# A change to a kernel

A Trainium2 kernel in raw Bass. Each change is traced through the code before it is run; then its result is given, and at the end why.

## The inputs

From the reference program:

~~~python
D_MODEL = 1024
BATCH = 1
SEQ = 256
DEPTH = 2
N_HEADS = 8
N_KV_HEADS = 2
HEAD_DIM = 64
ATTN_WIDTH = N_HEADS * HEAD_DIM
KV_WIDTH = N_KV_HEADS * HEAD_DIM
WINDOW = 128
BLOCK = 128
ROPE_DIM = HEAD_DIM // 4
ROPE_THETA = 500000.0
CONV_WIDTH = D_MODEL - ATTN_WIDTH
CONV_K = 3
MIX_WIDTH = ATTN_WIDTH + CONV_WIDTH
IN_WIDTH = ATTN_WIDTH + 2 * KV_WIDTH + 3 * CONV_WIDTH
SPLITS = (ATTN_WIDTH, ATTN_WIDTH + KV_WIDTH, ATTN_WIDTH + 2 * KV_WIDTH,
          ATTN_WIDTH + 2 * KV_WIDTH + CONV_WIDTH, ATTN_WIDTH + 2 * KV_WIDTH + 2 * CONV_WIDTH)
N_EXPERT_GROUPS = 4
EXPERTS_PER_GROUP = 8
N_EXPERTS = N_EXPERT_GROUPS * EXPERTS_PER_GROUP
TOP_K = 2
D_EXPERT = 512
MOE_BLOCK = 256
EPS = 1e-6
NEG_INF = -1e30
HEAD_DIM_2 = 128
ATTN_WIDTH_2 = N_HEADS * HEAD_DIM_2
IDX_HEADS = 16
IDX_DIM = 64
TOPK_MAX = 256
Q_BLOCK = 128
D_RNN = 1408
RNN_BLOCKS = 16
RNN_BLOCK_DIM = D_RNN // RNN_BLOCKS
CONV_WIDTH_2 = 4
LRU_C = 8.0
ROPE_THETA_2 = 10000.0
NORM_EPS = 1e-6
def setup_inputs(seed=0):
    out = dict(first_inputs(seed))
    for name, value in second_inputs(seed + 1).items():
        if name != "x":
            out[name + "_2"] = value
    return out
def setup_inputs(seed=0):
    import zlib
    import numpy as np
    out = dict(_drawn_inputs(seed))
    spreads = {}
    factors = {'attn_sink': 8.0,
     'norm_conv_out': 3.192,
     'b_router_group': 6.436,
     'b_router_expert': 4.127,
     'norm_g_2': 2.76,
     'conv_b_2': 3.291,
     'b_rg_2': 8.0,
     'b_ig_2': 8.0,
     'final_g_2': 2.78}
    for name, (base, spread) in spreads.items():
        noise = np.random.default_rng([zlib.crc32(name.encode()), seed]).standard_normal(out[name].shape)
        drawn = base * np.exp(spread * noise) if base else spread * noise
        out[name] = __import__('jax').numpy.asarray(drawn.astype(out[name].dtype))
    for name, factor in factors.items():
        out[name] = (out[name] * factor).astype(out[name].dtype)
    return out
~~~

## The kernel

This version passes the check below. Parts that the changes do not touch are left out, as marked.

~~~python
from contextlib import ExitStack
import numpy as np
import concourse.bass as bass
from concourse import mybir
F32 = mybir.dt.float32
I32 = mybir.dt.int32
ALU = mybir.AluOpType
ACT = mybir.ActivationFunctionType
AX = mybir.AxisListType
P = 128
SEQ = 256
NT = SEQ // P
D = 1024
KD = D // P
DEPTH = 2
EPS = 1e-6
NEG = -1e30
TAKEN = -3e38
HEADS = 8
HD1 = 64
KVH = 2
QW = HEADS * HD1
KVW = KVH * HD1
CW = D - QW
IN1 = QW + 2 * KVW + 3 * CW
ROT1 = 8
GROUPS = 4
PER_GROUP = 8
NE = GROUPS * PER_GROUP
DE = 512
FE = DE // P
SLOTS = 64
ROUNDS = SEQ // SLOTS
ROUTER_W = GROUPS + NE
HD2 = 128
AW2 = HEADS * HD2
IH = 16
ID = 64
TOPK = min(256, SEQ // 4)
RNN = 1408
RT = RNN // P
RB = 16
RBD = RNN // RB
LRU_C = 8.0
# ... lines 45 to 50 left out
MB2 = MA2 + D
IN2 = MB2 + D
BETWEEN = 2 * DEPTH
SECOND = BETWEEN + 1
FINAL = SECOND + DEPTH
RING = 6
SLOT_F = 4096
BANKS = 8
MOE_BANKS = 4
BLOCK_PAIRS = [(j, i) for j in range(RT) for i in range(RT)
               if i * P < -(-(j + 1) * P // RBD) * RBD and (i + 1) * P > (j * P // RBD) * RBD]
NBP = len(BLOCK_PAIRS)
COLS = {}
# ... lines 64 to 68 left out
NCOLS = _at
NROPE1 = NT * (HEADS + KVH) * ROT1
INV2 = HD2 // 2 + ID // 2
TWO_PI_PARTS = (6.28125, 0.0019340515136718750, 1.2556659146999e-6)
ROUNDER = 12582912.0
BESIDE_HEAD = [[("u", 1), ("gc", 2)], [("u", 2)], [("gc", 3)], [("u", 3), ("gb", 0)], [("gb", 1), ("gb", 2)], [("gb", 3)],
               [("out1", 0)], [("out1", 1)]]
OUT1 = [(0, 0, 1), (0, 1, 1), (0, 0, 0), (0, 1, 0), (1, 0, 1), (1, 0, 0), (1, 1, 1), (1, 1, 0)]
def psum_tiles():
    names = []
    for layer in range(DEPTH):
        names += [("hT", 2 * layer, j) for j in range(4)]
        names += [("q", layer, t) for t in range(NT)] + [("kv", layer, t) for t in range(NT)]
        names += [("gc", layer, j) for j in range(2)]
# ... lines 83 to 93 left out
    for layer in range(DEPTH):
# ... lines 95 to 114 left out
TILE = psum_tiles()
assert len(TILE) == max(TILE.values()) + 1
class Steps:
    def __init__(self, eng, own, base=None):
        self.eng, self.own, self.base, self.n, self.last = eng, own, base or {}, {}, None
    def value(self, sem):
        n = self.n.get(sem.name, 0)
        return self.base[sem.name] + n if sem.name in self.base else n
    def __call__(self, ins, sem=None):
        sem = sem or self.own
        ins.then_inc(sem, 1)
        self.n[sem.name] = self.n.get(sem.name, 0) + 1
        self.last = (sem, self.value(sem))
    def marks(self, ins, sem, value):
        ins.then_inc(sem, 1)
        self.last = (sem, value)
    def settle(self):
        if self.last is not None:
            self.eng.wait_ge(*self.last)
def program(nc, x_in, cols_in, rows_in, rope1_in, gains_in, router_in, w_in, w_out, w_gate, w_up, w_down,
            positions, w_in2, w_lru, w_oa, w_or, w_o, out, upto=99):
    with ExitStack() as ctx:
        def sem(name):
            return ctx.enter_context(nc.semaphore(name))
        ring = ctx.enter_context(nc.sbuf_tensor("ring", [P, RING, SLOT_F], F32))
        x = ctx.enter_context(nc.sbuf_tensor("x", [P, NT, D], F32))
        h = ctx.enter_context(nc.sbuf_tensor("h", [P, NT, D], F32))
        hT = ctx.enter_context(nc.sbuf_tensor("hT", [P, KD, SEQ], F32))
        ident = ctx.enter_context(nc.sbuf_tensor("ident", [P, P], F32))
        ones = ctx.enter_context(nc.sbuf_tensor("ones", [P, P], F32))
        zeros = ctx.enter_context(nc.sbuf_tensor("zeros", [P, P], F32))
        before = ctx.enter_context(nc.sbuf_tensor("before", [P, P], F32))
        iota_i = ctx.enter_context(nc.sbuf_tensor("iota_i", [P, SLOTS], I32))
        iota_f = ctx.enter_context(nc.sbuf_tensor("iota_f", [P, SLOTS], F32))
        cols = ctx.enter_context(nc.sbuf_tensor("cols", [P, DEPTH, NCOLS], F32))
        rows = ctx.enter_context(nc.sbuf_tensor("rows", [P, DEPTH * (ROUTER_W + HEADS) + INV2], F32))
        gain = ctx.enter_context(nc.sbuf_tensor("gain", [P, D], F32))
        ang = ctx.enter_context(nc.sbuf_tensor("ang", [P, NT, INV2], F32))
        cos2 = ctx.enter_context(nc.sbuf_tensor("cos2", [P, NT, INV2], F32))
        sin2 = ctx.enter_context(nc.sbuf_tensor("sin2", [P, NT, INV2], F32))
        pos_i = ctx.enter_context(nc.sbuf_tensor("pos_i", [P, NT], I32))
        pos_f = ctx.enter_context(nc.sbuf_tensor("pos_f", [P, NT], F32))
        decay = ctx.enter_context(nc.sbuf_tensor("decay", [P, DEPTH, RT], F32))
        lam_t = ctx.enter_context(nc.sbuf_tensor("lam_t", [P, 4, DEPTH, RT], F32))
        power = ctx.enter_context(nc.sbuf_tensor("power", [P, 4], F32))
        stat = ctx.enter_context(nc.sbuf_tensor("stat", [P, 64], F32))
        small = ctx.enter_context(nc.sbuf_tensor("small", [P, 15, NT, NE], F32))
        causal = ctx.enter_context(nc.sbuf_tensor("causal", [P, 3 * P], F32))
        top8 = ctx.enter_context(nc.sbuf_tensor("top8", [P, 16], F32))
        trips_i = ctx.enter_context(nc.sbuf_tensor("trips_i", [P, 2], I32))
        WORK = 18240
        work = ctx.enter_context(nc.sbuf_tensor("work", [P, WORK], F32))
        top = {}
        def carve(phase, *shape):
            n = int(np.prod(shape))
            at = top.get(phase, 0)
            top[phase] = at + n
            assert top[phase] <= WORK, (phase, top[phase])
            v = work[:, at:at + n]
            if len(shape) == 2:
                v = v.rearrange("p (a b) -> p a b", a=shape[0])
            if len(shape) == 3:
                v = v.rearrange("p (a b c) -> p a b c", a=shape[0], b=shape[1])
            return v
        window = carve("keep1", NT, SEQ)
        cos1 = carve("keep1", NROPE1)
        sin1 = carve("keep1", NROPE1)
        w_router = carve("keep1", KD, P)
        top["mix1"] = top["moe"] = top["keep1"]
        qkv = carve("mix1", NT, QW + 2 * KVW)
        kswap = carve("mix1", NT, KVW)
# ... lines 186 to 192 left out
        yc_t = carve("mix1", SEQ)
        yT = carve("mix1", KD, SEQ)
        sq = carve("mix1", KD, SEQ)
        s1 = carve("mix1", 2, NT, SEQ)
        pT1 = carve("mix1", 2, NT, SEQ)
        xg = carve("moe", 2 * KD, 2 * SLOTS)
        pick = carve("moe", NT, PER_GROUP, SLOTS)
        wpick = carve("moe", NT, PER_GROUP, SLOTS)
        comb = carve("moe", 2, SEQ)
        silu_g = carve("moe", 2, DE)
        hid = carve("moe", 2, DE)
        hidT = carve("moe", 2, FE * P)
        ysb = carve("moe", 2, D)
        assert top["moe"] <= WORK - D
        gain_second = work[:, WORK - D:]
        def gathered(b, half):
            return xg[:, b * KD + half * KD // 2:b * KD + (half + 1) * KD // 2].rearrange("p a b -> p (a b)")
        xr = carve("b2", RT, SEQ + TAPS2 - 1)
        xc = carve("b2", RT, SEQ)
        ra = carve("b2", RT, SEQ)
        ui = carve("b2", RT, SEQ)
        qT = carve("b2", HEADS, SEQ)
        kT = carve("b2", HEADS, SEQ)
        roped_at = top["b2"]
        roped = carve("b2", 4, 512)
        bias2 = carve("b2", 3 * P)
        iw = carve("b2", NT, IH)
        top["idx"] = roped_at
        relu = carve("idx", 2, 512)
        wk = carve("idx", 2, 3 * P)
        top["att"] = 0
        s2 = carve("att", 2, 3 * P)
        pT2 = carve("att", 2, 3 * P)
        assert top["att"] <= RT * (SEQ + 3)
        tanh_a = xr.rearrange("p a b -> p (a b)")[:, 0:RT * SEQ].rearrange("p (a b) -> p a b", a=RT)
        merged = xc.rearrange("p a b -> p (a b)")[:, 0:KD * SEQ].rearrange("p (a b) -> p a b", a=KD)
        ra_words, ui_words = (z.rearrange("p a b -> p (a b)") for z in (ra, ui))
        iqT = ra_words[:, 0:IH // 2 * SEQ].rearrange("p (a b) -> p a b", a=IH // 2)
# ... lines 231 to 234 left out
        banks = [ctx.enter_context(nc.psum_tensor(f"bank{b}", [P, 512], F32)) for b in range(BANKS)]
# ... lines 236 to 241 left out
        gain_second_loaded = sem("gain_second_loaded")
        router_loaded = sem("router_loaded")
        masks_ready = sem("masks_ready")
        own_dve = sem("dve_steps")
# ... lines 246 to 250 left out
        h_ready = sem("h_ready")
# ... lines 252 to 262 left out
        tables2_ready = sem("tables2_ready")
        lam_in = sem("lam_in")
        lam_exp = sem("lam_exp")
        decay_ready = sem("decay_ready")
        out_stored = sem("out_stored")
        SEGS = ["mix0", "moe0", "mix1", "moe1", "b2"]
        w_loaded = {s: [sem(f"w_loaded_{s}_{k}") for k in range(RING)] for s in SEGS}
        moe = [{n: sem(f"moe{l}_{n}") for n in ["picked", "wpicked", "full4", "full5", "full6", "full7", "read4", "read5",
                                                "read6", "read7", "silu", "scattered", "dve", "act", "x_ready"]}
               for l in range(DEPTH)]
        roped2 = sem("roped2")
        conv2_done = sem("conv2_done")
        tanh_ready = sem("tanh_ready")
# ... lines 276 to 287 left out
        def bank(name):
            return banks[TILE[name] % BANKS]
        def uses(name):
            return TILE[name] // BANKS + 1
        def full(eng, name):
            eng.wait_ge(psum_full[TILE[name] % BANKS], uses(name))
        def emptied(eng, name):
            eng.wait_ge(psum_read[TILE[name] % BANKS], uses(name))
        def col(layer, name, k, rows_=slice(0, P)):
            a, n = COLS[name]
            return cols[rows_, layer, a + k:a + k + 1]
        SINK0 = DEPTH * ROUTER_W
        INV0 = SINK0 + DEPTH * HEADS
        def mixer_piece(j):
            return (j + RING - 1) % RING
        def mixer_count(j):
            return 32 if j == RING else 16
        MIX_PIECES = [("in", 0, QW), ("in", QW, 2 * KVW), ("in", QW + 2 * KVW + CW, CW),
                      ("in", QW + 2 * KVW + 2 * CW, CW), ("in", QW + 2 * KVW, CW), ("out", 0, 512), ("out", 512, 512)]
        MIX_LAST = [("q", 1), ("kv", 1), ("gc", 3), ("u", 3), ("gb", 3), ("out1", 3), ("out1", 7)]
# ... lines 308 to 319 left out
        B2_LAST = ([("xr", 1), ("xr", 3), ("xr", 5)] + [("rope", c) for c in (1, 3, 5, 7, 9, 11, 13)]
                   + [("v", 1), ("v", 3)] + [("gates", RT - 1)] * 2 + [("gr", 1), ("gr", 3), ("gr", 5), ("ga", 3), ("ga", 7)]
                   + [("mb", 3), ("mb", 1), ("mb", 3), ("mb", 7), ("mb", 5), ("mb", 7),
                      ("ma", 3), ("ma", 3), ("ma", 7), ("ma", 7), ("out2", 1), ("out2", 3)])
        PXR, PROPE, PV, PLRU, PGR, PGA, PMB, PMA, PO = 0, 3, 10, 12, 14, 17, 19, 25, 29
        def piece(slot, k, n):
            return ring[:, slot, 0:k * n].rearrange("p (k n) -> p k n", k=k)
        T_COMB, T_GU, T_NEXT, T_HID, T_OUT, PAIR_TILES = 0, 1, 3, 5, 6, 8
        MOE_TILES = 4 * PAIR_TILES
        PER_BANK = MOE_TILES // MOE_BANKS
        def pair_last(p, idx):
            return PAIR_TILES * p + (T_GU, T_GU, T_GU + 1, T_GU + 1, T_OUT + 1, T_OUT + 1)[idx]
        block = ctx.enter_context(nc.Block())
        @block.sync
        def _(sp):
            for t in range(NT):
                sp.dma_start(x[:, t], x_in[t * P:(t + 1) * P]).then_inc(x_loaded[t], 16)
            for dst, src in ((rows[:], rows_in), (cols[:], cols_in), (pos_i[:], positions)):
                sp.dma_start(dst, src).then_inc(consts_loaded, 16)
            def left_by_experts(layer, slot):
                m = pair_last(3, slot)
                sp.wait_ge(moe[layer][f"full{4 + m % 4}"], last_turn * PER_BANK + (m // 4 + 1))
            def mixer(layer):
                for j, (kind, c0, n) in enumerate(MIX_PIECES):
                    slot = mixer_piece(j)
                    if j == RING:
                        full(sp, ("q", layer, 1))
                    elif layer > 0:
                        left_by_experts(layer - 1, slot)
                    src = (w_in if kind == "in" else w_out)[layer].rearrange("(k p) n -> p k n", p=P)
                    sp.dma_start(piece(slot, KD, n), src[:, :, c0:c0 + n]).then_inc(w_loaded[f"mix{layer}"][slot], 16)
            def expert_piece(layer, e0, p, idx):
                e = e0 + (2 * p + (idx % 2 if idx >= 4 else idx // 2))
                if idx >= 4:
                    src = w_down[layer].rearrange("e (k p) n -> e p k n", p=P)
                    dst = piece(idx, FE, D)
                else:
                    src = (w_gate if idx % 2 == 0 else w_up)[layer].rearrange("e (k p) n -> e p k n", p=P)
                    dst = piece(idx, KD, DE)
                sp.dma_start(dst, src[e]).then_inc(w_loaded[f"moe{layer}"][idx], 16)
            def experts(layer):
                for p in range(4):
                    for idx in range(6):
                        if p == 0:
                            nm, last = MIX_LAST[idx + 1]
                            full(sp, (nm, layer, last))
                        else:
                            m = pair_last(p - 1, idx)
                            sp.wait_ge(moe[layer][f"full{4 + m % 4}"], m // 4 + 1)
                        expert_piece(layer, 0, p, idx)
                sp.wait_ge(trips_ready, layer + 1)
                last = sp.value_load(trips_i[0:1, 1:2], min_val=GROUPS - 1, max_val=GROUPS * ROUNDS - 1)
                with sp.Fori(0, last) as i:
                    g = ((i + 1) % GROUPS) * PER_GROUP
                    for p in range(4):
                        for idx in range(6):
                            m = pair_last((p - 1) % 4, idx)
                            sp.wait_ge(moe[layer][f"full{4 + m % 4}"],
                                       i * PER_BANK + (m // 4 + 1 + (PER_BANK if p > 0 else 0)))
                            expert_piece(layer, g, p, idx)
                return last
            last_turn = None
            for layer in range(DEPTH):
                mixer(layer)
                last_turn = experts(layer)
            for layer in range(DEPTH):
                for j, (kind, c0, n) in enumerate(B2_PIECES):
                    at = layer * NB2 + j
                    slot = at % RING
                    if at < RING:
                        left_by_experts(DEPTH - 1, slot)
                    else:
                        nm, last = B2_LAST[(at - RING) % NB2]
                        full(sp, (nm, (at - RING) // NB2, last))
                    if kind == "lru":
                        dst, src = ring[:, slot, 0:n], w_lru[layer, c0]
                    elif kind == "or":
                        dst = piece(slot, RT, n)
                        src = w_or[layer].rearrange("(k p) n -> p k n", p=P)[:, :, c0:c0 + n]
                    else:
                        w = {"in": w_in2, "oa": w_oa, "o": w_o}[kind]
                        dst = piece(slot, KD, n)
                        src = w[layer].rearrange("(k p) n -> p k n", p=P)[:, :, c0:c0 + n]
                    sp.dma_start(dst, src).then_inc(w_loaded["b2"][slot], 16)
            for t in range(NT):
                sp.wait_ge(h_ready, NT * FINAL + t + 1)
                sp.dma_start(out[t * P:(t + 1) * P], h[:, t]).then_inc(out_stored, 16)
            sp.wait_ge(out_stored, 16 * NT)
        @block.gpsimd
        def _(pool):
            S = Steps(pool, own_pool)
# ... lines 411 to 429 left out
            pool.dma_start(w_router[:, :, 0:ROUTER_W],
                           router_in[0].rearrange("(k p) n -> p k n", p=P)).then_inc(router_loaded, 16)
            def inverse_root(src, dst, n):
                pool.tensor_tensor(dst, src, power[:, 0:n], ALU.pow).then_inc(rstd_ready, 1)
            def inverse_rms(stage):
                for t in range(NT):
                    pool.wait_ge(mean_ready, NT * stage + t + 1)
                    inverse_root(stat[:, 2 + t:3 + t], stat[:, 4 + t:5 + t], 1)
# ... lines 438 to 464 left out
        def _(act):
            S = Steps(act, own_act)
            def load_gain(stage):
                if stage > 0:
                    act.wait_ge(h_ready, 2 * stage)
                act.dma_start(gain[:], gains_in[stage]).then_inc(gain_loaded, 16)
            def square(stage, t):
                S(act.activation(h[:, t], x[:, t], ACT.Square, accum_out=stat[:, t:t + 1]), sumsq_ready)
            def even_hT(stage):
                for j in (0, 2):
                    full(act, ("hT", stage, j))
                    act.copy(hT[:, 2 * j:2 * j + 2].rearrange("p a b -> p (a b)"), bank(("hT", stage, j))[:]
                             ).then_inc(psum_read[TILE[("hT", stage, j)] % BANKS], 1)
            def empty(name, dst, src, func=ACT.Copy, **kw):
                full(act, name)
                act.activation(dst, src, func, **kw).then_inc(psum_read[TILE[name] % BANKS], 1)
            load_gain(0)
            act.dma_start(cos1, rope1_in[:, 0]).then_inc(rope1_loaded, 16)
# ... lines 483 to 486 left out
            def second_block_tables():
                act.wait_ge(consts_loaded, 48)
                act.wait_ge(lam_in, 1)
                act.activation(lam_t[:, 1], lam_t[:, 0], ACT.Exp, scale=-1.0).then_inc(lam_exp, 1)
                act.wait_ge(angles_ready, 1)
                S(act.activation(sin2[:], sin2[:], ACT.Sin))
                S(act.activation(cos2[:], cos2[:], ACT.Sin), tables2_ready)
            for layer in range(DEPTH):
                if layer > 0:
                    for t in range(NT):
                        act.wait_ge(moe[layer - 1]["x_ready"], t + 1)
                        square(2 * layer, t)
                even_hT(2 * layer)
# ... lines 500 to 506 left out
                def gate_tile(nm, j):
                    if nm in ("gc", "gb"):
                        empty((nm, layer, j), (gc if nm == "gc" else gb)[:, j], bank((nm, layer, j))[:, 0:SEQ])
# ... lines 510 to 515 left out
                def exponentials(hh):
                    act.wait_ge(negmax, layer * HEADS + hh + 1)
                    st = stat[:, 16 + 8 * (hh % 2):24 + 8 * (hh % 2)]
                    for qb in range(NT):
                        S(act.activation(s1[:, hh % 2, qb], s1[:, hh % 2, qb], ACT.Exp, bias=st[:, 2 + qb:3 + qb],
                                         accum_out=st[:, 4 + qb:5 + qb]))
                    S(act.activation(st[:, 6:8], st[:, 2:4], ACT.Exp,
                                     bias=rows[:, SINK0 + layer * HEADS + hh:SINK0 + layer * HEADS + hh + 1]), exps)
                def convolved(f):
                    act.wait_ge(conv_out, 4 * layer + f + 1)
                    S(act.activation(sq[:, 4 + f], yc[:, f], ACT.Square))
                    S(act.activation(yT[:, 4 + f], yc[:, f], ACT.Copy, scale=col(layer, "g_conv", f)), conv_sq)
# ... lines 528 to 545 left out
                              scale=col(layer, "g_attn", j))
                for t in range(NT):
                    emptied(act, ("out1", layer, 5 + 2 * t))
                    square(2 * layer + 1, t)
                even_hT(2 * layer + 1)
                load_gain(2 * layer + 2)
                if layer == DEPTH - 1:
                    act.dma_start(gain_second, gains_in[SECOND]).then_inc(gain_second_loaded, 16)
                act.wait_ge(route_exp_in, 2 * layer + 1)
                act.activation(small[:, 3, :, 0:GROUPS], small[:, 2, :, 0:GROUPS], ACT.Exp).then_inc(route_exp_out, 1)
                act.wait_ge(route_exp_in, 2 * layer + 2)
                act.activation(stat[:, 40:42], stat[:, 38:40], ACT.Exp).then_inc(route_exp_out, 1)
                empty(("gather", layer, 0), gathered(0, 0), bank(("gather", layer, 0))[:])
                act.wait_ge(trips_ready, layer + 1)
                n = act.value_load(trips_i[0:1, 0:1], min_val=GROUPS, max_val=GROUPS * ROUNDS)
                M = moe[layer]
                with act.Fori(0, n) as i:
                    def m_full(m):
                        act.wait_ge(M[f"full{4 + m % 4}"], i * PER_BANK + (m // 4 + 1))
                    def m_bank(m):
                        return banks[4 + m % 4]
                    for p in range(4):
                        b = p % 2
                        m0 = PAIR_TILES * p
                        for side in range(2):
                            m = m0 + T_GU + side
                            up, gate = (slice(0, 64), slice(64, P)) if side == 0 else (slice(64, P), slice(0, 64))
                            m_full(m)
                            act.activation(silu_g[up, b], m_bank(m)[gate, :], ACT.Silu).then_inc(M["silu"], 1)
# ... lines 575 to 581 left out
                        m_full(m)
                        act.copy(ysb[:, b, 0:512], m_bank(m)[:]).then_inc(M[f"read{4 + m % 4}"], 1)
            for t in range(NT):
                act.wait_ge(moe[DEPTH - 1]["x_ready"], t + 1)
                square(BETWEEN, t)
            for layer in range(DEPTH):
# ... lines 588 to 641 left out
                def exponentials2(hh):
                    act.wait_ge(negmax2, layer * HEADS + hh + 1)
                    st = stat[:, 16 + 8 * (hh % 2):24 + 8 * (hh % 2)]
                    b = hh % 2
                    S(act.activation(s2[:, b, 0:P], s2[:, b, 0:P], ACT.Exp, bias=st[:, 2:3], accum_out=st[:, 4:5]))
                    S(act.activation(s2[:, b, P:], s2[:, b, P:], ACT.Exp, bias=st[:, 3:4], accum_out=st[:, 5:6]), exps2)
                act.wait_ge(hidden_ready, layer + 1)
                def gate(hh):
                    empty(("ga", layer, hh), ga_all[:, hh], bank(("ga", layer, hh))[:, 0:SEQ])
# ... lines 651 to 672 left out
        def _(dve):
            S = Steps(dve, own_dve)
            def normalise(stage, t, dst=h):
                k = NT * stage + t + 1
                dve.wait_ge(sumsq_ready, k)
# ... lines 678 to 680 left out
                if stage == SECOND:
                    dve.wait_ge(gain_second_loaded, 16)
                else:
                    dve.wait_ge(gain_loaded, 16 * (stage + (stage < SECOND)))
                S(dve.scalar_tensor_tensor(out=dst[:, t], in0=x[:, t], scalar=stat[:, 4 + t:5 + t],
                                           in1=gain_second if stage == SECOND else gain[:],
                                           op0=ALU.mult, op1=ALU.mult), h_ready)
            def odd_hT(stage):
                for j in (1, 3):
                    name = ("hT", stage, j)
                    full(dve, name)
                    dve.tensor_copy(hT[:, 2 * j:2 * j + 2].rearrange("p a b -> p (a b)"), bank(name)[:]
                                    ).then_inc(psum_read[TILE[name] % BANKS], 1)
# ... lines 694 to 743 left out
            def first_mixer(layer):
# ... lines 745 to 772 left out
                def gated_input(j):
                    name = ("u", layer, j)
                    emptied(dve, ("gc", layer, j))
                    full(dve, name)
                    S.settle()
                    S.marks(dve.tensor_tensor(cu[:, j, 1:SEQ + 1], bank(name)[:, 0:SEQ], gc[:, j], ALU.mult),
                            psum_read[TILE[name] % BANKS], uses(name))
# ... lines 780 to 793 left out
                def weights(hh):
                    st = stat[:, 16 + 8 * (hh % 2):24 + 8 * (hh % 2)]
                    dve.wait_ge(exps, layer * HEADS + hh + 1)
                    S(dve.tensor_tensor(st[:, 4:6], st[:, 4:6], st[:, 6:8], ALU.add))
                    S.settle()
                    S(dve.reciprocal(st[:, 4:6], st[:, 4:6]))
                    S.settle()
                    for qb in range(NT):
                        S(dve.tensor_scalar(s1[:, hh % 2, qb], s1[:, hh % 2, qb], st[:, 4 + qb:5 + qb], None, ALU.mult),
                          probs if qb == NT - 1 else None)
# ... lines 804 to 818 left out
                for i in range(8):
# ... lines 820 to 827 left out
                    if i in (5, 7):
                        S.settle()
                        normalise(stage + 1, t)
            def pick_first(dst, src, mx, idx, wide, far):
                n = src.shape[-1]
                S(dve.tensor_tensor(dst, src, mx.unsqueeze(2).to_broadcast([P, NT, n]), ALU.is_equal))
                S.settle()
                S(dve.scalar_tensor_tensor(out=wide, in0=dst, scalar=-far, in1=idx, op0=ALU.mult, op1=ALU.add))
                S.settle()
                S(dve.tensor_reduce(stat[:, 42:44], wide, AX.X, ALU.min))
                S.settle()
                S(dve.tensor_tensor(dst, wide, stat[:, 42:44].unsqueeze(2).to_broadcast([P, NT, n]), ALU.is_equal))
                S.settle()
# ... lines 841 to 907 left out
            def turns(layer):
                S.settle()
                for r in range(1, ROUNDS):
                    S(dve.tensor_scalar(stat[:, 50 + r:51 + r], stat[:, 50:51], float(SLOTS * r), float(GROUPS),
                                        ALU.is_gt, ALU.mult))
                S.settle()
                S(dve.tensor_reduce(stat[:, 54:55], stat[:, 51:50 + ROUNDS], AX.X, ALU.add))
                S.settle()
                S(dve.tensor_scalar(trips_i[:, 1:2], stat[:, 54:55], float(GROUPS - 1), None, ALU.add))
                S(dve.tensor_scalar(trips_i[:, 0:1], stat[:, 54:55], float(GROUPS), None, ALU.add), trips_ready)
                S.settle()
            def experts(layer):
                M = moe[layer]
                def picks(T, g):
                    slots = small[:, 14, :, bass.ds(g, PER_GROUP)]
                    for t in range(NT):
                        T(dve.tensor_tensor(pick[:, t], iota_f[:].unsqueeze(1).to_broadcast([P, PER_GROUP, SLOTS]),
                                            slots[:, t].unsqueeze(2).to_broadcast([P, PER_GROUP, SLOTS]), ALU.is_equal))
                    T.settle()
                    T(dve.tensor_scalar(slots, slots, -float(SLOTS), None, ALU.add), M["picked"])
                def weighted_picks(T, g):
                    gates = small[:, 12, :, bass.ds(g, PER_GROUP)]
                    T.settle()
                    for t in range(NT):
                        T(dve.tensor_tensor(wpick[:, t], pick[:, t],
                                            gates[:, t].unsqueeze(2).to_broadcast([P, PER_GROUP, SLOTS]), ALU.mult),
                          M["wpicked"] if t == NT - 1 else None)
                    T.settle()
# ... lines 936 to 942 left out
                STEPS = 3
                with dve.Fori(0, n) as i:
                    T = Steps(dve, M["dve"], {M["dve"].name: i * STEPS, M["picked"].name: i + 1,
                                              M["wpicked"].name: i + 1})
                    next_group = ((i + 1) % GROUPS) * PER_GROUP
                    def m_full(m):
                        dve.wait_ge(M[f"full{4 + m % 4}"], i * PER_BANK + (m // 4 + 1))
                    def m_bank(m):
                        return banks[4 + m % 4]
                    for p in range(4):
# ... lines 953 to 957 left out
                        for side in range(2):
                            m = m0 + T_GU + side
                            up = slice(0, 64) if side == 0 else slice(64, P)
                            dve.wait_ge(M["silu"], i * 8 + (2 * p + side + 1))
                            dve.tensor_tensor(hid[up, b], silu_g[up, b], m_bank(m)[up, :], ALU.mult
                                              ).then_inc(M[f"read{4 + m % 4}"], 1)
# ... lines 964 to 971 left out
                        m_full(m)
                        dve.tensor_copy(ysb[:, b, 512:], m_bank(m)[:]).then_inc(M[f"read{4 + m % 4}"], 1)
                    assert T.n[M["dve"].name] == STEPS
                dve.wait_ge(M["scattered"], n)
                for t in range(NT):
# ... lines 977 to 979 left out
                for t in range(NT):
                    normalise(2 * layer + 2, t, h if layer + 1 < DEPTH else x)
            def second(layer):
                stage = SECOND + layer
                if layer == 0:
                    dve.wait_ge(tables2_ready, 1)
                S(dve.memset(xr[:, :, 0:TAPS2 - 1], 0.0))
                odd_hT(stage)
                for j in range(RT):
                    emptied(dve, ("xr", layer, j // 2))
                    if j == 0:
                        S.settle()
                    S(dve.tensor_scalar(xc[:, j], xr[:, j, 0:SEQ], col(layer, "conv2", j), col(layer, "conv2_b", j),
# ... lines 993 to 999 left out
                for c in range(14):
# ... lines 1001 to 1007 left out
                    nh = 512 // (2 * half) if c < 12 else 1
                    src = bank(name)[:, 0:nh * 2 * half].rearrange("p (h s d) -> p h s d", h=nh, s=2)
                    dst = roped[:, c % 4, 0:nh * 2 * half].rearrange("p (h s d) -> p h s d", h=nh, s=2)
                    tmp = ropetmp[:, c % 2, 0:nh * 2 * half].rearrange("p (h s d) -> p h s d", h=nh, s=2)
# ... lines 1012 to 1101 left out
                def weights(hh):
                    st = stat[:, 16 + 8 * (hh % 2):24 + 8 * (hh % 2)]
                    b = hh % 2
                    dve.wait_ge(exps2, layer * HEADS + hh + 1)
                    S(dve.reciprocal(st[:, 4:6], st[:, 4:6]))
                    S.settle()
                    S(dve.tensor_scalar(s2[:, b, 0:P], s2[:, b, 0:P], st[:, 4:5], None, ALU.mult))
                    S(dve.tensor_scalar(s2[:, b, P:], s2[:, b, P:], st[:, 5:6], None, ALU.mult), probs2)
                def attended(hh):
                    name = ("Y2", layer, hh)
                    full(dve, name)
                    S.marks(dve.tensor_copy(qT[:, hh], bank(name)[:, 0:SEQ]), psum_read[TILE[name] % BANKS], uses(name))
# ... lines 1114 to 1162 left out
        def _(pe):
            def claim(name):
                if TILE[name] >= BANKS:
                    pe.wait_ge(psum_read[TILE[name] % BANKS], uses(name) - 1)
            def done(mm, name):
                mm.then_inc(psum_full[TILE[name] % BANKS], 1)
# ... lines 1169 to 1183 left out
            def by_token(name, w, n, t):
                claim(name)
                for k in range(KD):
                    mm = pe.matmul(bank(name)[:, 0:n], hT[:, k, t * P:(t + 1) * P], w[:, k, 0:n],
                                   start=(k == 0), stop=(k == KD - 1))
                done(mm, name)
            def by_feature(dst, w, f, rhs=None, nk=KD):
                rhs = hT if rhs is None else rhs
                for k in range(nk):
                    mm = pe.matmul(dst, w[:, k, f * P:(f + 1) * P], rhs[:, k], start=(k == 0), stop=(k == nk - 1))
                return mm
            def gather(dst, half, pair):
                for kk in range(KD // 2):
                    k = half * KD // 2 + kk
                    for t in range(NT):
                        mm = pe.matmul(dst[:, kk * P:(kk + 1) * P], h[:, t, k * P:(k + 1) * P],
                                       pick[:, t, 2 * pair:2 * pair + 2].rearrange("p a b -> p (a b)"),
                                       start=(t == 0), stop=(t == NT - 1))
                return mm
            pe.wait_ge(masks_ready, 1)
            for layer in range(DEPTH):
                seg = f"mix{layer}"
                def arrive(j):
                    pe.wait_ge(w_loaded[seg][mixer_piece(j)], mixer_count(j))
                    return piece(mixer_piece(j), KD, MIX_PIECES[j][2])
                turn_h(2 * layer)
# ... lines 1210 to 1215 left out
                def gate_tile(nm, j):
                    w_ = arrive({"gc": 2, "u": 3, "gb": 4}[nm])
                    name = (nm, layer, j)
                    claim(name)
                    done(by_feature(bank(name)[:, 0:SEQ], w_, j), name)
# ... lines 1221 to 1234 left out
                def scores(hh):
                    name = ("S1", layer, hh)
                    claim(name)
                    r = slice(64 * (hh % 2), 64 * (hh % 2) + 64)
                    kk = kT1[r, 0 if hh % 2 == hh // 4 else 1]
                    for qb in range(NT):
                        mm = pe.matmul(bank(name)[:, qb * SEQ:(qb + 1) * SEQ], qT1[r, hh // 2, qb * P:(qb + 1) * P], kk,
                                       start=True, stop=True)
                    done(mm, name)
                def mixer_out(i):
                    hf, t, part = OUT1[i]
                    name = ("out1", layer, i)
                    w_ = arrive(5 + hf)
                    claim(name)
                    for j in range(4):
                        mm = pe.matmul(bank(name)[:], yT[:, 4 * part + j, t * P:(t + 1) * P], w_[:, 4 * part + j],
                                       start=(j == 0), stop=(j == 3))
                    done(mm, name)
# ... lines 1253 to 1307 left out
                A = small[:, 10]
# ... lines 1309 to 1313 left out
                done(mm, name)
                pe.wait_ge(moe[layer]["picked"], 1)
                for half in range(2):
                    name = ("gather", layer, half)
                    claim(name)
                    done(gather(bank(name), half, 0), name)
                M = moe[layer]
                seg = f"moe{layer}"
                last_static = TILE[("gather", layer, 1)]
                for b in range(BANKS):
# ... lines 1324 to 1329 left out
                with pe.Fori(0, n) as i:
                    def m_claim(m):
                        if m >= MOE_BANKS:
                            pe.wait_ge(M[f"read{4 + m % 4}"], i * PER_BANK + m // 4)
                    def m_emptied(m):
                        pe.wait_ge(M[f"read{4 + m % 4}"], i * PER_BANK + (m // 4 + 1))
                    def m_bank(m):
                        return banks[4 + m % 4]
                    def m_done(mm, m):
                        mm.then_inc(M[f"full{4 + m % 4}"], 1)
                    def loaded(idx, p):
                        pe.wait_ge(w_loaded[seg][idx], (i * 4 + (p + 1)) * 16)
                    def scatter(p):
                        b = p % 2
                        for m in (T_COMB, T_OUT, T_OUT + 1):
                            m_emptied(PAIR_TILES * p + m)
                        for t in range(NT):
                            for hf in range(2):
                                mm = pe.matmul(banks[2 * t + hf][:], comb[:, b, t * P:(t + 1) * P],
                                               ysb[:, b, hf * 512:(hf + 1) * 512], start=False, stop=True,
                                               skip_group_check=True)
                        return mm
                    for p in range(4):
                        b = p % 2
# ... lines 1354 to 1361 left out
                        if p > 0:
                            m_emptied(m0 - PAIR_TILES + T_NEXT)
                            m_emptied(m0 - PAIR_TILES + T_NEXT + 1)
                        for side in range(2):
                            m = m0 + T_GU + side
                            up, gate = (slice(0, 64), slice(64, P)) if side == 0 else (slice(64, P), slice(0, 64))
                            wg, wu = piece(2 * side, KD, DE), piece(2 * side + 1, KD, DE)
                            loaded(2 * side, p)
                            loaded(2 * side + 1, p)
                            m_claim(m)
                            for k in range(KD):
                                lhs = xg[:, b * KD + k, side * SLOTS:(side + 1) * SLOTS]
                                pe.matmul(m_bank(m)[gate, :], lhs, wg[:, k], start=(k == 0), stop=(k == KD - 1),
                                          skip_group_check=True)
                                mu = pe.matmul(m_bank(m)[up, :], lhs, wu[:, k], start=(k == 0), stop=(k == KD - 1),
                                               skip_group_check=True)
                            m_done(mu, m)
# ... lines 1379 to 1410 left out
                    for half in range(2):
                        m_emptied(PAIR_TILES * 3 + T_NEXT + half)
            pe.wait_ge(moe[DEPTH - 1]["x_ready"], NT)
            for layer in range(DEPTH):
                def arrive2(j):
                    at = layer * NB2 + j
                    kind, _, n = B2_PIECES[j]
                    pe.wait_ge(w_loaded["b2"][at % RING], 16 * (at // RING + 1))
                    if kind == "lru":
                        return ring[:, at % RING, 0:n].rearrange("p (b n) -> p b n", n=P)
                    return piece(at % RING, RT if kind == "or" else KD, n)
                turn_h(SECOND + layer)
                def rnn_inputs(nm, p0):
                    for j in range(6):
                        if j % 2 == 0:
                            w_ = arrive2(p0 + j // 2)
                        name = (nm, layer, j)
                        claim(name)
                        for f in range(min(2, RT - 2 * j)):
                            mm = by_feature(bank(name)[:, f * SEQ:(f + 1) * SEQ], w_, 2 * (j % 2) + f)
                        done(mm, name)
                rnn_inputs("xr", PXR)
                def turn_rope(c):
                    name = ("ropeT", layer, c)
                    claim(name)
                    pe.wait_ge(roped2, 14 * layer + c + 1)
                    for k in range(4 if c < 12 else 1):
                        mm = pe.transpose(bank(name)[:, k * P:(k + 1) * P], roped[:, c % 4, k * P:(k + 1) * P], ident[:])
                    done(mm, name)
# ... lines 1440 to 1483 left out
                def scores2(hh):
                    name = ("S2", layer, hh)
                    claim(name)
                    pe.matmul(bank(name)[:, 0:P], qT[:, hh, 0:P], kT[:, hh, 0:P], start=True, stop=True)
                    mm = pe.matmul(bank(name)[:, P:3 * P], qT[:, hh, P:], kT[:, hh], start=True, stop=True)
                    done(mm, name)
# ... lines 1490 to 1493 left out
                def gate(hh):
                    name = ("ga", layer, hh)
                    w_ = arrive2(PGA + hh // 4)
                    claim(name)
                    done(by_feature(bank(name)[:, 0:SEQ], w_, hh % 4), name)
# ... lines 1499 to 1548 left out
def _columns(v):
    return v.reshape(-1, P).T
def _block_diagonal(w):
    whole = np.zeros((RNN, RNN), w.dtype)
    for b in range(RB):
        whole[b * RBD:(b + 1) * RBD, b * RBD:(b + 1) * RBD] = w[b]
    return np.concatenate([whole[i * P:(i + 1) * P, j * P:(j + 1) * P] for j, i in BLOCK_PAIRS], axis=1)
def kernel(**inputs):
# ... lines 1557 to 1564 left out
    def inverse_frequencies(theta, dim):
        return (f(theta) ** (-np.arange(0, dim, 2, dtype=f) / f(dim))).astype(f)
# ... lines 1567 to 1587 left out
    args = {k: nc.dram_tensor(f"{k}_dram", v.shape, mybir.dt.from_np(v.dtype), kind="ExternalInput").ap()
            for k, v in arrays.items()}
    out = nc.dram_tensor("out_dram", (SEQ, D), F32, kind="ExternalOutput").ap()
# ... lines 1591 to 1594 left out
~~~

## The check

Each version is built for the chip and then run in the instruction-level simulator with its race detector on. The run must end, and the outputs must be finite and agree with the reference within bounds. A version can fail by a data race, a semaphore race, a deadlock, NaN or inf, wrong values, a read of memory that it has not written, or a refusal by the build. The simulator fills memory that was never written with NaN and refuses most reads of bytes that still belong to an earlier tile.

## Change 1, to the kernel above

~~~diff
--- before.py
+++ after.py
@@ -54,6 +54,7 @@
 SECOND = BETWEEN + 1
 FINAL = SECOND + DEPTH
 RING = 6
+EXTRA = 2
 SLOT_F = 4096
 BANKS = 8
 MOE_BANKS = 4
@@ -202,9 +203,10 @@
         silu_g = carve("moe", 2, DE)
         hid = carve("moe", 2, DE)
         hidT = carve("moe", 2, FE * P)
-        ysb = carve("moe", 2, D)
-        assert top["moe"] <= WORK - D
-        gain_second = work[:, WORK - D:]
+        ysb = hT[:].rearrange("p a b -> p (a b)").rearrange("p (a b) -> p a b", a=2)
+        extra = work[:, WORK - EXTRA * SLOT_F:].rearrange("p (a b) -> p a b", a=EXTRA)
+        assert top["moe"] <= WORK - EXTRA * SLOT_F
+        gain_second = w_router.rearrange("p a b -> p (a b)")
         def gathered(b, half):
             return xg[:, b * KD + half * KD // 2:b * KD + (half + 1) * KD // 2].rearrange("p a b -> p (a b)")
         xr = carve("b2", RT, SEQ + TAPS2 - 1)
@@ -266,7 +268,7 @@
         decay_ready = sem("decay_ready")
         out_stored = sem("out_stored")
         SEGS = ["mix0", "moe0", "mix1", "moe1", "b2"]
-        w_loaded = {s: [sem(f"w_loaded_{s}_{k}") for k in range(RING)] for s in SEGS}
+        w_loaded = {s: [sem(f"w_loaded_{s}_{k}") for k in range(RING + EXTRA)] for s in SEGS}
         moe = [{n: sem(f"moe{l}_{n}") for n in ["picked", "wpicked", "full4", "full5", "full6", "full7", "read4", "read5",
                                                 "read6", "read7", "silu", "scattered", "dve", "act", "x_ready"]}
                for l in range(DEPTH)]
@@ -323,10 +325,15 @@
                       ("ma", 3), ("ma", 3), ("ma", 7), ("ma", 7), ("out2", 1), ("out2", 3)])
         PXR, PROPE, PV, PLRU, PGR, PGA, PMB, PMA, PO = 0, 3, 10, 12, 14, 17, 19, 25, 29
         def piece(slot, k, n):
-            return ring[:, slot, 0:k * n].rearrange("p (k n) -> p k n", k=k)
+            words = ring[:, slot, 0:k * n] if slot < RING else extra[:, slot - RING, 0:k * n]
+            return words.rearrange("p (k n) -> p k n", k=k)
         T_COMB, T_GU, T_NEXT, T_HID, T_OUT, PAIR_TILES = 0, 1, 3, 5, 6, 8
         MOE_TILES = 4 * PAIR_TILES
         PER_BANK = MOE_TILES // MOE_BANKS
+        def expert_slot(p, idx):
+            return RING + idx if idx < EXTRA and p % 2 == 1 else idx
+        def pairs_back(idx):
+            return 2 if idx < EXTRA else 1
         def pair_last(p, idx):
             return PAIR_TILES * p + (T_GU, T_GU, T_GU + 1, T_GU + 1, T_OUT + 1, T_OUT + 1)[idx]
         block = ctx.enter_context(nc.Block())
@@ -337,7 +344,7 @@
             for dst, src in ((rows[:], rows_in), (cols[:], cols_in), (pos_i[:], positions)):
                 sp.dma_start(dst, src).then_inc(consts_loaded, 16)
             def left_by_experts(layer, slot):
-                m = pair_last(3, slot)
+                m = pair_last(4 - pairs_back(slot), slot)
                 sp.wait_ge(moe[layer][f"full{4 + m % 4}"], last_turn * PER_BANK + (m // 4 + 1))
             def mixer(layer):
                 for j, (kind, c0, n) in enumerate(MIX_PIECES):
@@ -350,21 +357,24 @@
                     sp.dma_start(piece(slot, KD, n), src[:, :, c0:c0 + n]).then_inc(w_loaded[f"mix{layer}"][slot], 16)
             def expert_piece(layer, e0, p, idx):
                 e = e0 + (2 * p + (idx % 2 if idx >= 4 else idx // 2))
+                slot = expert_slot(p, idx)
                 if idx >= 4:
                     src = w_down[layer].rearrange("e (k p) n -> e p k n", p=P)
-                    dst = piece(idx, FE, D)
+                    dst = piece(slot, FE, D)
                 else:
                     src = (w_gate if idx % 2 == 0 else w_up)[layer].rearrange("e (k p) n -> e p k n", p=P)
-                    dst = piece(idx, KD, DE)
-                sp.dma_start(dst, src[e]).then_inc(w_loaded[f"moe{layer}"][idx], 16)
+                    dst = piece(slot, KD, DE)
+                sp.dma_start(dst, src[e]).then_inc(w_loaded[f"moe{layer}"][slot], 16)
             def experts(layer):
                 for p in range(4):
                     for idx in range(6):
                         if p == 0:
                             nm, last = MIX_LAST[idx + 1]
                             full(sp, (nm, layer, last))
+                        elif p < pairs_back(idx):
+                            emptied(sp, ("out1", layer, 7))
                         else:
-                            m = pair_last(p - 1, idx)
+                            m = pair_last(p - pairs_back(idx), idx)
                             sp.wait_ge(moe[layer][f"full{4 + m % 4}"], m // 4 + 1)
                         expert_piece(layer, 0, p, idx)
                 sp.wait_ge(trips_ready, layer + 1)
@@ -373,9 +383,10 @@
                     g = ((i + 1) % GROUPS) * PER_GROUP
                     for p in range(4):
                         for idx in range(6):
-                            m = pair_last((p - 1) % 4, idx)
+                            back = pairs_back(idx)
+                            m = pair_last((p - back) % 4, idx)
                             sp.wait_ge(moe[layer][f"full{4 + m % 4}"],
-                                       i * PER_BANK + (m // 4 + 1 + (PER_BANK if p > 0 else 0)))
+                                       i * PER_BANK + (m // 4 + 1 + (PER_BANK if p >= back else 0)))
                             expert_piece(layer, g, p, idx)
                 return last
             last_turn = None
@@ -549,12 +560,13 @@
                     square(2 * layer + 1, t)
                 even_hT(2 * layer + 1)
                 load_gain(2 * layer + 2)
-                if layer == DEPTH - 1:
-                    act.dma_start(gain_second, gains_in[SECOND]).then_inc(gain_second_loaded, 16)
                 act.wait_ge(route_exp_in, 2 * layer + 1)
                 act.activation(small[:, 3, :, 0:GROUPS], small[:, 2, :, 0:GROUPS], ACT.Exp).then_inc(route_exp_out, 1)
                 act.wait_ge(route_exp_in, 2 * layer + 2)
                 act.activation(stat[:, 40:42], stat[:, 38:40], ACT.Exp).then_inc(route_exp_out, 1)
+                if layer == DEPTH - 1:
+                    full(act, ("rank", layer, 0))
+                    act.dma_start(gain_second, gains_in[SECOND]).then_inc(gain_second_loaded, 16)
                 empty(("gather", layer, 0), gathered(0, 0), bank(("gather", layer, 0))[:])
                 act.wait_ge(trips_ready, layer + 1)
                 n = act.value_load(trips_i[0:1, 0:1], min_val=GROUPS, max_val=GROUPS * ROUNDS)
@@ -983,6 +995,7 @@
                 stage = SECOND + layer
                 if layer == 0:
                     dve.wait_ge(tables2_ready, 1)
+                    S.settle()
                 S(dve.memset(xr[:, :, 0:TAPS2 - 1], 0.0))
                 odd_hT(stage)
                 for j in range(RT):
@@ -1338,7 +1351,8 @@
                     def m_done(mm, m):
                         mm.then_inc(M[f"full{4 + m % 4}"], 1)
                     def loaded(idx, p):
-                        pe.wait_ge(w_loaded[seg][idx], (i * 4 + (p + 1)) * 16)
+                        back = pairs_back(idx)
+                        pe.wait_ge(w_loaded[seg][expert_slot(p, idx)], (i * (4 // back) + (p // back + 1)) * 16)
                     def scatter(p):
                         b = p % 2
                         for m in (T_COMB, T_OUT, T_OUT + 1):
@@ -1365,7 +1379,7 @@
                         for side in range(2):
                             m = m0 + T_GU + side
                             up, gate = (slice(0, 64), slice(64, P)) if side == 0 else (slice(64, P), slice(0, 64))
-                            wg, wu = piece(2 * side, KD, DE), piece(2 * side + 1, KD, DE)
+                            wg, wu = (piece(expert_slot(p, 2 * side + k), KD, DE) for k in range(2))
                             loaded(2 * side, p)
                             loaded(2 * side + 1, p)
                             m_claim(m)
~~~

### Trace

1. The diff, hunk by hunk:
- `EXTRA = 2` is added.
- `ysb` leaves `work` and becomes a view of `hT`. `extra` takes the last 8192 words of `work`. `gain_second` becomes the words of `w_router`.
- `w_loaded` grows to 8 semaphores per segment.
- `piece` learns slots 6 and 7, and `expert_slot` and `pairs_back` are new.
- `left_by_experts` uses `4 - pairs_back(slot)`.
- `expert_piece` and the static and looped waits in SP's `experts` use the new slots. One static wait becomes `emptied(sp, ("out1", layer, 7))`.
- ACT's `gain_second` DMA moves behind the two route exponentials and a new `full(act, ("rank", layer, 0))`.
- DVE gets `S.settle()` before the `xr` memset.
- PE's `loaded` and the `wg`/`wu` views follow the new slots.

2. Does the space hold? keep1 is 512 + 160 + 160 + 1024 = 1856 words. moe adds xg 2048, pick 1024, wpick 1024, comb 512, silu_g 1024, hid 1024 and hidT 1024, which is 7680. The top is 9536 words, or 38144 bytes. The limit is 18240 - 8192 = 10048 words, or 40192 bytes, so the assert holds. `work` itself does not grow. `hT` has 8 × 256 = 2048 words, exactly 2 × 1024 for `ysb`. `w_router` has 8 × 128 = 1024 = D words, so the gain fits. Ten semaphores are added. The visible families hold 40 for `w_loaded`, 30 for `moe` and 16 for the PSUM banks, plus single names.

3. Slots in the static turn. `idx` 0 and 1 use slots 0 and 1 at p = 0, 2 and slots 6 and 7 at p = 1, 3.
- p = 0 waits for the mixer tile that last read the slot, as before.
- p = 1 satisfies `p < 2` and waits for `out1` 7 to be emptied.
- p = 2, idx 0: `pair_last(0, 0)` = 1, so full5 >= 1, the reader of slot 0.
- p = 3: `pair_last(1, 0)` = 9, so full5 >= 3, the reader of slot 6.

For idx 2 to 5 the distance stays 1. Each refill therefore follows its own last reader. `m_done(mu, m)` marks the last matmul of the side, after both `wg` and `wu`.

4. Slots in the loop, with PER_BANK = 8. For idx 0:
- p = 0 takes pair 2, m = 17, full5 >= 8i + 5.
- p = 1 takes pair 3, m = 25, full5 >= 8i + 7.
- p = 2 takes pair 0, m = 1, 8i + 9.
- p = 3 takes pair 1, m = 9, 8i + 11.

These are turn i for the first two and turn i + 1 for the others, as `p >= back` selects. At i = 0 and at the last trip the same formulas name the preceding occupant of the slot.

5. PE's counts. Slot 0: p = 0 waits (2i + 1)·16 and p = 2 waits (2i + 2)·16. Slot 6: p = 1 gives 1//2 + 1 = 1 and p = 3 gives 2, the same counts. SP issues exactly two loads per turn into each of these slots. idx 2 to 5 keep 4i + p + 1. Could two DMAs be in flight on one semaphore? The Trainium skill's DMA page warns that such sharing lets a count pass early. A refill waits on the matmul that itself waited for the full count, so only one is in flight. `wg, wu` unpack a two-element generator at once, with slots p-dependent for side 0 and 2, 3 for side 1.

6. The handover to the next mixer. Slots 0 and 1 are last used by pair 2: m = 17, threshold `last_turn`·8 + 5. Slots 2 to 5 keep pair 3. Slots 6 and 7 are not ring slots of the mixer or of the second block. Their last load is pair 3's, and PE consumes it before the final scatter.

7. Does `extra` (words 10048 to 18239) meet mixer data? Some mix1 carves are left out, but s1, pT1, sq or yT can lie there. SP's first write waits for the read of `out1` 7. PE reads `yT` for all eight `out1` tiles, and matmuls complete in program order, so its reads have ended. Softmax buffers feed `yT`, squares feed the scales that DVE applies to the `out1` tiles, and both are finished earlier in that chain. Return direction: layer 1's mixer, and the second block's `kT` or `roped`, start after `x_ready`, which follows `scattered`, after PE's last read of slots 6 and 7. Left-out lines could use the high part of `work` as scratch; the printed ones do not during the experts.

8. Can that new SP wait block? p = 0's six loads are issued first, and idx 5 already waits for `out1` 7 full. DVE empties it from the mixer path without any expert load. No cycle appears.

9. `ysb` over `hT`. ACT writes words 0–511 and 1024–1535, and DVE the other halves. The last moe-phase reader of `hT` is the router product on PE, before the gathers. `m_full` of T_OUT is a later PE matmul, so the overwrite is ordered. Scatter reads `ysb`; the next `even_hT` and `odd_hT` wait for transposes that PE issues after the scatter. The expert gather reads `h`, not `hT`. Every half is written before scatter through `m_emptied` of T_OUT and T_OUT + 1.

10. `gain_second` over `w_router`, words 832 to 1855. The last reader is layer 1's router matmul. The ACT DMA now waits on the second `route_exp_in` and on the rank tile, both downstream of it. The rank matmul needs no work that ACT issues after this wait, so this adds no loop. The router and `psum_tiles` are partly left out, so the rank name is not printed. The printed `A = small[:, 10]` product before the gathers sits where such a tile belongs. DVE still waits `gain_second_loaded` >= 16 before reading.

11. Second block overlap: `xr` starts at word 0 with rows of 259, so rows 3 to 7 cross 832 to 1855. The memset of row 4's head, at 1036, would follow DVE's own read of `gain_second`. The added `S.settle()` waits on the last recorded DVE step. The call of the SECOND normalisation is left out, but its step is recorded in `S` as `h_ready`, and a later step would also settle it. ACT's writes to `xr` follow PE's `xr` tiles, which need `hT` of SECOND, hence both normalised tiles. For layer 1 the stage uses `gain`, not these words.

12. Weighing: counts, slots and reuse distances agree on all trips. The riskiest new access is SP's DMA into `extra` at p = 1 over mixer buffers, closed by `emptied(sp, ("out1", layer, 7))`. Next is the memset over the gain, closed by the new settle. Remaining doubt lies in left-out scratch uses and the rank name. The forecast is that the version passes.

Verdict before the run: it passes the check (chance of passing: 87 in 100).

### Result

The version passed the check.

## Why change 1 passed

A near version failed with a data race:

~~~text
RaceCondition: Single-core race (core 0)
WRITE(work) without proper synchronization with prior op READ(work) which is DVE instruction #541, but this WRITE is only synchronized with DVE instructions through #540.
[cut]
~~~

From that version to this one:

~~~diff
--- before.py
+++ after.py
@@ -996,4 +996,5 @@
                 if layer == 0:
                     dve.wait_ge(tables2_ready, 1)
+                    S.settle()
                 S(dve.memset(xr[:, :, 0:TAPS2 - 1], 0.0))
                 odd_hT(stage)
~~~

The weakest place is the new home of the second block's gain. `gain_second` was `work[:, WORK - D:]`, words 17216 to 18239. It now lies on `w_router`, words 832 to 1855. The array `xr` starts at word 0 with rows of 259 words, so `S(dve.memset(xr[:, :, 0:TAPS2 - 1], 0.0))` writes the heads of rows 4 to 7, at words 1036, 1295, 1554 and 1813, inside the gain.

DVE has just read that gain as `in1` of the `scalar_tensor_tensor` in `normalise`. `dve.wait_ge(tables2_ready, 1)` says nothing about that read. The added `S.settle()` waits for the last recorded DVE step.

The near version lacks only this line. Its message names a WRITE to `work` against the READ by DVE instruction #541, with DVE synchronised only through #540. The pair is likely the memset and the second token tile's normalisation, since the message does not name the buffers' views. In the old kernel the separate addresses protected the same memset: its last head starts at word 2590.

The rule is from the message: program order between DVE compute instructions does not count as synchronisation, so a write over bytes that an earlier one has read needs a wait or an explicit drain. The skill's Vector page measures a same-engine read-after-write as unsafe. It does not measure this write-after-read, and no chip run is shown.

The trace in hindsight. The forecast was right. Step 11 decided it: it found the memset over the gain and closed it with the new `S.settle()`, which the near run confirms. Recounted: 1856 + 7680 = 9536 words against 10048; thresholds 8i + 5, 8i + 7, 8i + 9, 8i + 11 for slots 0 and 6; row 4 of `xr` at word 1036. Step 12 ranked the DMA into `extra` above this overlap; the near run shows only the latter failing. Steps 7, 9, 10 and 11 rest partly on left-out lines: the mix1 carves, the router's last read of `hT`, the `("rank", layer, 0)` name and the place of the SECOND normalisation. The pass settles those doubts for the simulator only.

To carry over. When a buffer moves onto words that another phase's array covers, compute which rows of that array land in it, and check that the first write there, even on the engine that last read the buffer, is ordered behind that read by a wait or an explicit drain.
